# A change to a kernel

A Trainium2 kernel in Tile for eight cores. Each change is traced through the code before it is run; then its result is given, and at the end why.

## The reference

~~~python
import jax, jax.numpy as jnp
from jax import lax
import numpy as np
D_MODEL = 1024
BATCH = 1
SEQ = 1024
DEPTH = 1
N_META = 16
HEAD_DIM = 64
MIX_WIDTH = D_MODEL
W_A = MIX_WIDTH // 2
W_B = MIX_WIDTH - W_A
N_HEADS_A = W_A // HEAD_DIM
N_HEADS_B = W_B // HEAD_DIM
CONV_A_WIDTH = 3
CONV_B_WIDTH = 31
IN_PROJ_WIDTH = 3 * W_A + 2 * W_B
D_FF = ((8 * D_MODEL // 3 + 255) // 256) * 256
RMS_EPS = 1e-6
LN_EPS = 1e-5
kernel_name = "hybrid_shortconv_conformer_block"
def rms_norm(x, g):
    xf = x.astype(jnp.float32)
    y = xf * lax.rsqrt(jnp.mean(xf * xf, axis=-1, keepdims=True) + RMS_EPS)
    return (y * g.astype(jnp.float32)).astype(x.dtype)
def layer_norm(x, g, b):
    xf = x.astype(jnp.float32)
    mu = jnp.mean(xf, axis=-1, keepdims=True)
    var = jnp.mean(jnp.square(xf - mu), axis=-1, keepdims=True)
    y = (xf - mu) * lax.rsqrt(var + LN_EPS)
    return (y * g.astype(jnp.float32) + b.astype(jnp.float32)).astype(x.dtype)
def causal_depthwise_conv(u, w):
    k = w.shape[0]
    return lax.conv_general_dilated(
        u, w[:, None, :].astype(u.dtype),
        window_strides=(1,), padding=[(k - 1, 0)],
        dimension_numbers=("NWC", "WIO", "NWC"),
        feature_group_count=u.shape[-1])
def mixer(xn, w_in, conv_a_w, conv_b_w, conv_b_bias, ln_b_gain, ln_b_bias, w_out):
    h = jnp.einsum("btd,de->bte", xn, w_in)
    b_gate, c_gate, h_a, glu_val, glu_gate = jnp.split(
        h, [W_A, 2 * W_A, 3 * W_A, 3 * W_A + W_B], axis=-1)
    y_a = b_gate * causal_depthwise_conv(c_gate * h_a, conv_a_w)
    g = glu_val * jax.nn.sigmoid(glu_gate)
    z = causal_depthwise_conv(g, conv_b_w) + conv_b_bias.astype(g.dtype)
    y_b = jax.nn.silu(layer_norm(z, ln_b_gain, ln_b_bias))
    y = jnp.concatenate([y_a, y_b], axis=-1)
    return jnp.einsum("bte,ed->btd", y, w_out)
def swiglu(xn, w_gate, w_up, w_down):
    a = jnp.einsum("btd,df->btf", xn, w_gate)
    u = jnp.einsum("btd,df->btf", xn, w_up)
    return jnp.einsum("btf,fd->btd", jax.nn.silu(a) * u, w_down)
def setup_float32(seed: int = 0) -> dict:
    key = jax.random.key(0)
    ks = jax.random.split(key, 20)
    f32 = jnp.float32
    def nrm(k, shape, scale):
        return jax.random.normal(k, shape, f32) * scale
    def gain(k, n):
        return jnp.ones((DEPTH, n), f32) + 0.05 * jax.random.normal(k, (DEPTH, n), f32)
    return {
        "x": jax.random.normal(ks[0], (BATCH, SEQ, D_MODEL), f32),
        "meta_tokens": nrm(ks[1], (N_META, D_MODEL), 1.0),
        "pre_mix_norm": gain(ks[2], D_MODEL),
        "w_in": nrm(ks[3], (DEPTH, D_MODEL, IN_PROJ_WIDTH), D_MODEL ** -0.5),
        "conv_a_w": nrm(ks[4], (DEPTH, CONV_A_WIDTH, W_A), CONV_A_WIDTH ** -0.5),
        "conv_b_w": nrm(ks[5], (DEPTH, CONV_B_WIDTH, W_B), CONV_B_WIDTH ** -0.5),
        "conv_b_bias": nrm(ks[6], (DEPTH, W_B), 0.02),
        "ln_b_gain": gain(ks[7], W_B),
        "ln_b_bias": nrm(ks[8], (DEPTH, W_B), 0.02),
        "w_out": nrm(ks[9], (DEPTH, MIX_WIDTH, D_MODEL), MIX_WIDTH ** -0.5),
        "post_mix_norm": gain(ks[10], D_MODEL),
        "pre_ffn_norm": gain(ks[11], D_MODEL),
        "w_gate": nrm(ks[12], (DEPTH, D_MODEL, D_FF), D_MODEL ** -0.5),
        "w_up": nrm(ks[13], (DEPTH, D_MODEL, D_FF), D_MODEL ** -0.5),
        "w_down": nrm(ks[14], (DEPTH, D_FF, D_MODEL), D_FF ** -0.5),
        "post_ffn_norm": gain(ks[15], D_MODEL),
    }
def reference_float32(x, meta_tokens, pre_mix_norm, w_in, conv_a_w, conv_b_w, conv_b_bias,
              ln_b_gain, ln_b_bias, w_out, post_mix_norm, pre_ffn_norm,
              w_gate, w_up, w_down, post_ffn_norm):
    b = x.shape[0]
    meta = jnp.broadcast_to(meta_tokens[None].astype(x.dtype), (b, N_META, x.shape[-1]))
    h = jnp.concatenate([meta, x], axis=1)
    for l in range(DEPTH):
        mix = mixer(rms_norm(h, pre_mix_norm[l]), w_in[l], conv_a_w[l], conv_b_w[l],
                    conv_b_bias[l], ln_b_gain[l], ln_b_bias[l], w_out[l])
        h = h + rms_norm(mix, post_mix_norm[l])
        ff = swiglu(rms_norm(h, pre_ffn_norm[l]), w_gate[l], w_up[l], w_down[l])
        h = h + rms_norm(ff, post_ffn_norm[l])
    return h[:, N_META:, :]
_drawn_inputs = setup_float32
def setup_float32(seed=0):
    import zlib
    import numpy as np
    out = dict(_drawn_inputs(seed))
    spreads = {}
    factors = {'conv_b_bias': 3.372, 'ln_b_bias': 6.503}
    for name, (base, spread) in spreads.items():
        noise = np.random.default_rng([zlib.crc32(name.encode()), seed]).standard_normal(out[name].shape)
        drawn = base * np.exp(spread * noise) if base else spread * noise
        out[name] = __import__('jax').numpy.asarray(drawn.astype(out[name].dtype))
    for name, factor in factors.items():
        out[name] = (out[name] * factor).astype(out[name].dtype)
    return out
def setup_inputs():
    return {k: jnp.asarray(v).astype(jnp.bfloat16) for k, v in setup_float32(0).items()}
def reference(**inputs):
    out = reference_float32(**{k: v.astype(jnp.float32) for k, v in inputs.items()})
    return jax.tree.map(lambda v: v.astype(jnp.bfloat16), out)
~~~

## The kernel

This version passes the check below.

~~~python
import ml_dtypes
import numpy as np
import concourse.bass as bass
from concourse import mybir
from concourse.libnrt import logical_to_physical_core_id
from concourse.replica_groups import get_dma_mask_from_physical
BF = mybir.dt.bfloat16
F32 = mybir.dt.float32
I32 = mybir.dt.int32
ACT = mybir.ActivationFunctionType
ALU = mybir.AluOpType
RSQRT = ACT.Abs_reciprocal_sqrt
POOL = mybir.EngineType.Pool
SP = mybir.EngineType.SP
ACTE = mybir.EngineType.Activation
D = 1024
TOK = 128
META = 16
HALO = 32
NT = TOK + HALO
DFF = 1408
KT = D // 128
FT = DFF // 128
RMS_EPS = 1e-6
LN_EPS = 1e-5
ARMS = 256
def input_shard_spec():
    return {
        "w_gate": (None, None, "hbm"),
        "w_up": (None, None, "hbm"),
        "w_down": (None, "hbm", None),
    }
def core_of(arm, rank):
    logical = arm.logical - arm.logical % 8 + rank
    me = int(arm) % 128
    phys = logical_to_physical_core_id(logical, arm.node_id_4)
    return phys % 8, get_dma_mask_from_physical(me, phys)
def constants():
    p = np.arange(128)[:, None]
    ident = (p == np.arange(128)[None]).astype(np.float32)
    sel = np.zeros((128, 2, 34), np.float32)
    for pi in range(2):
        for m in range(32):
            k = 30 - (m - pi)
            if 0 <= k <= 30:
                sel[k, pi, m] = 0.5
        sel[31, pi, 32] = 1.0
        sel[32, pi, 33] = 1.0
    return np.concatenate([ident, sel.reshape(128, 68), np.zeros((128, 60))], axis=1).astype(ml_dtypes.bfloat16)
def kernel(tc, ins, outs):
    nc = tc.nc
    V, S, G, T = nc.vector, nc.scalar, nc.gpsimd, nc.tensor
    with (
        tc.manual_schedule(),
        tc.sbuf_pool(name="const", bufs=1) as cp,
        tc.sbuf_pool(name="wts", bufs=1) as wp,
        tc.sbuf_pool(name="act", bufs=1) as ap,
        tc.sbuf_pool(name="work", bufs=3) as kp,
        tc.sbuf_pool(name="tiny", bufs=4) as tp,
        tc.psum_pool(name="psum", bufs=8) as pp,
    ):
        def psum(shape, dt=F32):
            return pp.tile(shape, dt, tag="ps", name="ps")
        const_t = nc.inline_tensor(constants(), name="const_bf")
        cst = cp.tile([128, 256], BF, name="cst")
        ident = cst[:, 0:128]
        sel = cst[0:33, 128:196].rearrange("k (a m) -> k a m", a=2)
        made = cp.tile([128, 192], BF, name="made")
        ident2, blk = made[:, 0:64], made[:, 64:192]
        cmb = cp.tile([128, 256], F32, name="cmb")
        w_in = wp.tile([128, 5, KT, 512], BF, name="w_in", tag="early")
        w_in_src = ins["w_in"][0].rearrange("(k p) (s e) -> p s k e", p=128, s=5)
        w_out = wp.tile([128, KT, D], BF, name="w_out")
        w_out_src = ins["w_out"][0].rearrange("(k p) d -> p k d", p=128)
        w_g = wp.tile([128, KT, DFF], BF, name="w_g")
        w_u = wp.tile([128, KT, DFF], BF, name="w_u")
        gsrc = ins["w_gate"][0].rearrange("(k p) f -> p k f", p=128)
        usrc = ins["w_up"][0].rearrange("(k p) f -> p k f", p=128)
        xt = ap.tile([128, D], BF, name="xt")
        xhm = ap.tile([HALO, D], BF, name="xhm")
        V.memset(xhm[:], 0.0)
        x2 = ins["x"][0]
        ones = cp.tile([128, 128], BF, name="ones")
        V.memset(ones[:], 1.0)
        V.memset(blk, 0.0)
        for h in range(2):
            V.memset(blk[h * 64:(h + 1) * 64, h * 64:(h + 1) * 64], 1.0 / 512)
        for arm in tc.SwitchCoreId([SP], n=ARMS):
            r = arm.logical % 8
            nc.sync.dma_start(out=xt[:], in_=x2[r * TOK:(r + 1) * TOK, :])
        nc.sync.dma_start(out=w_in[:, 4, 0:2], in_=w_in_src[:, 4, 0:2])
        for arm in tc.SwitchCoreId([SP], n=ARMS):
            r = arm.logical % 8
            h = (r * TOK + (D - HALO)) % D
            if r:
                nc.sync.dma_start(out=xhm[:], in_=x2[h:h + HALO, :])
            else:
                nc.sync.dma_start(out=xhm[HALO - META:, :], in_=ins["meta_tokens"][:, :])
        eps = cp.tile([128, 2], F32, name="eps")
        V.memset(eps[:, 0:1], RMS_EPS)
        V.memset(eps[:, 1:2], LN_EPS)
        junk_a = cp.tile([128, 8], F32, name="junk_a")
        tables = []
        def act_table(fn):
            tables.append(fn)
            S.activation(junk_a[:, len(tables) - 1:len(tables)], eps[:, 0:1], fn)
        act_table(RSQRT)
        S.dma_start(out=cst[:], in_=const_t[:, :])
        prm = cp.tile([4, 512], BF, name="prm")
        S.dma_start(out=prm[3:4, :], in_=ins["ln_b_bias"][0:1, :])
        hg = [ap.tile([128, 512], BF, name=f"hg{o}") for o in range(2)]
        wbn = cp.tile([33, 512], BF, name="wbn")
        gns = cp.tile([8, 128], BF, name="gns")
        G.dma_start(out=gns[:], in_=ins["pre_mix_norm"][0].rearrange("(k p) -> k p", p=128))
        G.dma_start(out=wbn[0:31, :], in_=ins["conv_b_w"][0])
        G.dma_start(out=wbn[31:32, :], in_=ins["conv_b_bias"][0:1, :])
        G.dma_start(out=wbn[32:33, :], in_=ins["ln_b_gain"][0:1, :])
        G.dma_start(out=prm[0:3, :], in_=ins["conv_a_w"][0])
        gpm, gpr = [cp.tile([128, 512], BF, name=nm) for nm in ("gpm", "gpr")]
        for t, nm in ((gpm, "post_mix_norm"), (gpr, "pre_ffn_norm")):
            V.memset(t[:], 0.0)
            for h in range(2):
                G.dma_start(out=t[h * 64:(h + 1) * 64:32, :],
                            in_=ins[nm][0:1, h * 512:(h + 1) * 512].broadcast_to([2, 512]))
        for lo, hi in ((2, 4), (4, 8)):
            nc.sync.dma_start(out=w_in[:, 4, lo:hi], in_=w_in_src[:, 4, lo:hi])
        for s in (3, 1, 2, 0):
            for c in (slice(0, 256), slice(256, 512)):
                nc.sync.dma_start(out=w_in[:, s, :, c], in_=w_in_src[:, s, :, c])
        def halves(name, src, parts=2):
            t = cp.tile([128, D // parts], BF, name=name)
            for h in range(parts):
                n = 128 // parts
                nc.sync.dma_start(
                    out=t[h * n:(h + 1) * n, :],
                    in_=src[0:1, h * (D // parts):(h + 1) * (D // parts)].broadcast_to([n, D // parts]))
            return t
        for lo, hi in ((0, 4), (4, 6), (6, 8)):
            nc.sync.dma_start(out=w_out[:, lo:hi], in_=w_out_src[:, lo:hi])
        def ffn_loads(*cols):
            for lo, hi in cols:
                for w, src in ((w_g, gsrc), (w_u, usrc)):
                    for k in range(0, KT, 2):
                        nc.sync.dma_start(out=w[:, k:k + 2, lo:hi], in_=src[:, k:k + 2, lo:hi])
        ffn_loads((0, 256), (256, 512))
        ss0 = cp.tile([128, 4], F32, name="ss0")
        V.memset(ss0[:], 1.0)
        def keep_warm(n):
            warm = psum([128, 128])
            for _ in range(n):
                T.matmul(warm[:], ones[:], ones[:], start=True, stop=True)
        keep_warm(32)
        xn = ap.tile([128, D], BF, name="xn")
        junk1 = kp.tile([128, D], BF, tag="junk", name="junk", bufs=1)
        S.activation(junk1[:, 0:640], xt[:, 0:640], ACT.Square, accum_out=ss0[:, 0:1])
        V.scalar_tensor_tensor(out=xn[:, 0:384], in0=xt[:, 640:1024], scalar=1.0, in1=xt[:, 640:1024],
                               op0=ALU.mult, op1=ALU.mult, accum_out=ss0[:, 1:2])
        V.tensor_scalar(out=ss0[:, 2:3], in0=ss0[:, 1:2], scalar1=1.0 / D, scalar2=RMS_EPS,
                        op0=ALU.mult, op1=ALU.add)
        rs0 = cp.tile([128, 2], F32, name="rs0")
        gcol_ps = psum([128, 8])
        T.matmul(gcol_ps[:], gns[:], ident[0:8, 0:8], start=True, stop=True)
        keep_warm(1)
        gcol = cp.tile([128, 8], F32, name="gcol")
        S.activation(rs0[:, 0:1], ss0[:, 0:1], RSQRT, scale=1.0 / D, bias=ss0[:, 2:3])
        xhn = ap.tile([HALO, D], BF, name="xhn")
        for h in range(2):
            cs_ = slice(h * 512, (h + 1) * 512)
            V.tensor_scalar(out=xn[:, cs_], in0=xt[:, cs_], scalar1=rs0[:, 0:1], scalar2=None, op0=ALU.mult)
        V.tensor_copy(out=gcol[:], in_=gcol_ps[:])
        V.tensor_add(ident2, ident[:, 0:64], ident[:, 64:128])
        junk1 = kp.tile([128, D], BF, tag="junk", name="junk", bufs=1)
        S.activation(junk1[0:HALO, :], xhm[:], ACT.Square, accum_out=ss0[0:HALO, 3:4])
        S.activation(rs0[0:HALO, 1:2], ss0[0:HALO, 3:4], RSQRT, scale=1.0 / D, bias=eps[0:HALO, 0:1])
        xT = ap.tile([128, KT, NT], BF, name="xT")
        tps, tph = [psum([128, 2, 128]) for _ in range(4)], psum([128, KT, HALO])
        for k in range(KT):
            T.matmul(tps[k // 2][:, k % 2, :], xn[:, k * 128:(k + 1) * 128], ident, start=True, stop=True)
        for k in (0, 4):
            V.tensor_tensor(out=xT[:, k:k + 2, HALO:], in0=tps[k // 2][:],
                            in1=gcol[:, k:k + 2].unsqueeze(2).broadcast_to([128, 2, 128]), op=ALU.mult)
        for k in (2, 3, 6, 7):
            S.activation(xT[:, k, HALO:], tps[k // 2][:, k % 2, :], ACT.Copy, scale=gcol[:, k:k + 1])
        V.tensor_scalar(out=xhn[:], in0=xhm[:], scalar1=rs0[0:HALO, 1:2], scalar2=None,
                        op0=ALU.mult)
        tap = psum([128, 8, 34])
        def halo_T():
            for k in range(KT):
                T.matmul(tph[:, k, :], xhn[:, k * 128:(k + 1) * 128], ident[0:HALO, 0:HALO], start=True, stop=True)
            V.tensor_tensor(out=xT[:, :, 0:HALO], in0=tph[:], in1=gcol[:].unsqueeze(2).broadcast_to([128, KT, HALO]),
                            op=ALU.mult)
        toe = wp.tile([128, 8, 16, 2, 64], BF, name="toe", tag="toe")
        def build_toe(g, eng):
            eng.tensor_tensor(
                out=toe[:, g].rearrange("p j o (c d) -> p (j o) c d", d=2),
                in0=wt2[:, g].unsqueeze(2).broadcast_to([128, 32, 32, 2]),
                in1=ident2.rearrange("p (c d) -> p c d", d=2).unsqueeze(1).broadcast_to([128, 32, 32, 2]),
                op=ALU.mult,
            )
        def in_proj(sec, g, off):
            ps = psum([128, NT])
            for k in range(KT):
                T.matmul(ps[:, off:], w_in[:, sec, k, g * 128:(g + 1) * 128], xT[:, k, off:],
                         start=(k == 0), stop=(k == KT - 1))
            return ps
        gg = ap.tile([128, 8, NT // 2], BF, name="gg")
        gates = [psum([128, NT]) for _ in range(4)]
        pps = psum([128, 4, 4])
        pcol = cp.tile([128, 4, 4], F32, name="pcol")
        def gate(k, c, stop=False):
            for g in range(4):
                T.matmul(gates[g][:, c], w_in[:, 4, k, g * 128:(g + 1) * 128], xT[:, k, c],
                         start=(k == 0 and not stop), stop=stop)
        wt2 = cp.tile([128, 8, 32, 2], BF, name="wt2")
        zbias = cp.tile([128, 8], F32, name="zbias")
        lng = cp.tile([128, 8, 2], BF, name="lng")
        gd = cp.tile([128, 2, 8, 64], BF, name="gd")
        def taps():
            for pi in range(2):
                for g in range(8):
                    T.matmul(tap[pi * 64:(pi + 1) * 64, g, :], wbn[:, g * 64:(g + 1) * 64], sel[:, pi, :],
                             start=True, stop=True)
            S.copy(out=wt2[:], in_=tap[:, :, 0:32].unsqueeze(3).broadcast_to([128, 8, 32, 2]))
            S.copy(out=zbias[:].unsqueeze(2), in_=tap[:, :, 32:33])
            S.copy(out=lng[:], in_=tap[:, :, 33:34].broadcast_to([128, 8, 2]))
            for g in range(4):
                T.matmul(pps[:, g, :], prm[:, g * 128:(g + 1) * 128], ident[0:4, 0:4], start=True, stop=True)
            S.copy(out=pcol[:], in_=pps[:])
            act_table(ACT.Tanh)
        for k in range(4):
            gate(k, slice(HALO, NT))
        halo_T()
        taps()
        gate(4, slice(HALO, NT))
        gate(4, slice(0, HALO))
        for k in range(5, KT):
            gate(k, slice(0, NT))
        for k in range(3, -1, -1):
            gate(k, slice(0, HALO), k == 0)
        build_toe(6, G)
        build_toe(7, G)
        for h in range(2):
            G.tensor_copy(out=cmb[:, h * 64:(h + 1) * 64], in_=ident2)
        for a in range(4):
            r = slice(a * 32, (a + 1) * 32)
            G.tensor_copy(out=cmb[r, 128:256].rearrange("p (b c) -> p b c", b=4),
                          in_=ident[r, r].unsqueeze(1).broadcast_to([32, 4, 32]))
        xr = [ap.tile([128, 512], BF, name=f"xr{o}") for o in range(2)]
        xg = [ap.tile([128, 512], F32, name=f"xg{o}") for o in range(2)]
        gmr = ap.tile([128, 512], F32, name="gmr")
        for o in range(2):
            for h in range(2):
                G.tensor_copy(out=xr[o][h * 64:(h + 1) * 64, :],
                              in_=xt[o * 64:(o + 1) * 64, h * 512:(h + 1) * 512])
        th = []
        for g in range(4):
            t = ap.tile([128, NT], BF, name=f"th{g}")
            S.activation(t[:], gates[g][:], ACT.Tanh, scale=0.5)
            th.append(t)
        act_table(RSQRT)
        def glu_b(g):
            ps = in_proj(3, g, 0)
            for hh in range(2):
                rows = slice(hh * 64, (hh + 1) * 64)
                for p in range(2):
                    V.scalar_tensor_tensor(
                        out=gg[p * 64:(p + 1) * 64, 2 * g + hh, :],
                        in0=th[g][rows, p::2], scalar=1.0, in1=ps[rows, p::2],
                        op0=ALU.add, op1=ALU.mult)
        build_toe(0, V)
        build_toe(1, V)
        build_toe(2, V)
        for g in range(4):
            glu_b(g)
        build_toe(3, V)
        build_toe(4, V)
        cs = []
        A0 = HALO - 2
        for g in range(4):
            pc = in_proj(1, g, A0)
            t = ap.tile([128, NT], BF, name=f"cs{g}")
            S.copy(out=t[:, A0:], in_=pc[:, A0:])
            cs.append(t)
        z = ap.tile([128, 8, 64], BF, name="z")
        zq = ap.tile([128, 8, 64], BF, name="zq")
        NB = HALO // 2
        def conv(q):
            for g in ((0, 1, 2, 3) if q == 0 else (6, 7, 4, 5)):
                pz = psum([128, 64])
                for j in range(16):
                    T.matmul(pz[:], toe[:, g, j].rearrange("p o c -> p (o c)"),
                             gg[:, g, NB - j:NB - j + 64], start=(j == 0), stop=(j == 15))
                S.activation(z[:, g, :], pz[:], ACT.Identity, bias=zbias[:, g:g + 1])
        conv(0)
        build_toe(5, V)
        S.activation(zq[:, 0:4], z[:, 0:4], ACT.Square)
        ya = [ap.tile([128, TOK], F32, name=f"ca{g}") for g in range(4)]
        us = []
        for g in range(4):
            ph = in_proj(2, g, A0)
            u = kp.tile([128, NT], BF, tag="u", name="u", bufs=4)
            V.tensor_mul(u[:, A0:], cs[g][:, A0:], ph[:, A0:])
            us.append(u)
            if g in (1, 2):
                t = (gpm, gpr)[g - 1]
                V.stream_shuffle(t[:].bitcast(F32), t[:].bitcast(F32), [0] * 32)
            S.activation(ya[g][:], u[:, A0:NT - 2], ACT.Copy, scale=pcol[:, g, 0:1])
        G.tensor_mul(gmr[:], gpm[:], gpr[:])
        G.tensor_mul(xg[0][:], xr[0][:], gpr[:])
        conv(1)
        for gp in (0, 2):
            for j in (1, 2):
                for g in (gp, gp + 1):
                    V.scalar_tensor_tensor(out=ya[g][:], in0=us[g][:, A0 + j:NT - 2 + j], scalar=pcol[:, g, j:j + 1],
                                           in1=ya[g][:], op0=ALU.mult, op1=ALU.add)
        for p in range(2):
            V.tensor_tensor(
                out=gd[:, p].rearrange("q g (c d) -> q g c d", d=2),
                in0=ident[:, p * 64:(p + 1) * 64].rearrange("q (c d) -> q c d", d=2).unsqueeze(1)
                .broadcast_to([128, 8, 32, 2]),
                in1=lng[:].unsqueeze(2).broadcast_to([128, 8, 32, 2]), op=ALU.mult)
        S.activation(zq[:, 4:8], z[:, 4:8], ACT.Square)
        pst = psum([128, 2, 64])
        def stats(lo, hi):
            for g in range(lo, hi):
                T.matmul(pst[:, 0, :], blk, z[:, g, :], start=(g == 0), stop=(g == 7))
        def stats2(lo, hi):
            for g in range(lo, hi):
                T.matmul(pst2[:], blk, zq[:, g, :], start=(g == 0), stop=(g == 7))
        pst2 = psum([128, 64])
        yT = ap.tile([128, 8, TOK], BF, name="yT")
        pbs = []
        def b_proj(g):
            pb = psum([128, TOK])
            for k in range(KT):
                T.matmul(pb[:], w_in[:, 0, k, g * 128:(g + 1) * 128], xT[:, k, HALO:],
                         start=(k == 0), stop=(k == KT - 1))
            bs = kp.tile([128, TOK], BF, tag="bs", name="bs", bufs=4)
            return pb, bs
        def b_evac(g, pb, bs, eng):
            if eng is S:
                S.copy(out=bs[:], in_=pb[:])
            else:
                V.tensor_copy(out=bs[:], in_=pb[:])
            G.tensor_mul(yT[:, g, :], ya[g][:], bs[:])
        mu = pst[:, 0, :]
        m2 = ap.tile([128, 64], F32, name="m2")
        zc = ap.tile([128, 8, 64], F32, name="zc")
        var = ap.tile([128, 64], F32, name="var")
        rs = ap.tile([128, 64], F32, name="rs")
        zn = zq
        stats(0, 4)
        stats2(0, 4)
        b_evac(0, *b_proj(0), S)
        stats(4, 8)
        stats2(4, 8)
        S.activation(m2[:], mu, ACT.Square)
        V.tensor_sub(var[:], pst2[:], m2[:])
        V.tensor_scalar(out=var[:], in0=var[:], scalar1=0.0, scalar2=None, op0=ALU.max)
        V.tensor_sub(zc[:], z[:], mu.unsqueeze(1).broadcast_to([128, 8, 64]))
        pb1 = b_proj(1)
        S.activation(rs[:], var[:], RSQRT, bias=eps[:, 1:2])
        act_table(ACT.Silu)
        b_evac(1, *pb1, V)
        pb2, pb3 = b_proj(2), b_proj(3)
        for gp in range(2):
            g4 = slice(gp * 4, (gp + 1) * 4)
            V.tensor_mul(zn[:, g4, :], zc[:, g4, :], rs[:].unsqueeze(1).broadcast_to([128, 4, 64]))
            if gp == 0:
                b_evac(2, *pb2, V)
        b_evac(3, *pb3, V)
        def shuffle(gp):
            zs = psum([128, 2, 2, 64])
            for j in range(2):
                for p in range(2):
                    for hh in range(2):
                        g = (gp * 2 + j) * 2 + hh
                        T.matmul(zs[hh * 64:(hh + 1) * 64, j, p, :], gd[:, p, g, :], zn[:, g, :],
                                 start=True, stop=True)
            for j in range(2):
                g = gp * 2 + j
                S.activation(yT[:, 4 + g, :].rearrange("c (t p) -> c t p", p=2),
                             zs[:, j].rearrange("c p t -> c t p"), ACT.Silu, bias=pcol[:, g, 3:4])
        late = wp.tile([128, 5 * KT * 512], BF, name="late", tag="early")
        w_d = late[:, 0:FT * D].rearrange("p (i d) -> p i d", i=FT)
        aT = late[:, FT * D:FT * (D + 256)].rearrange("p (i t) -> p i t", i=FT)
        rest = late[:, FT * (D + 256):FT * (D + 256) + 6144]
        hres = [rest[:, o * 1024:(o + 1) * 1024].bitcast(F32) for o in range(2)]
        mixr = [rest[:, 2048 + o * 1024:3072 + o * 1024].bitcast(F32) for o in range(2)]
        mixg = [rest[:, 4096 + o * 512:4608 + o * 512] for o in range(2)]
        mixs = [rest[:, 5120 + o * 512:5632 + o * 512] for o in range(2)]
        dsrc = ins["w_down"][0].rearrange("(k p) d -> p k d", p=128)
        HTo = ap.tile([128, 2, 4, 2, 64], BF, name="HTo")
        HTp = ap.tile([128, 2, 4, 2, 64], BF, name="HTp")
        rp0 = ap.tile([128, 512], BF, name="rp0")
        rpq = [ap.tile([128, 256], BF, name=f"rpq{o}") for o in range(2)]
        got = wp.tile([128, 4, 8, 256], BF, name="got", tag="toe")
        got0 = got[:, 0:2].rearrange("p a r c -> p (a r c)").rearrange("p (r c) -> p r c", r=8)
        gotq = [got[:, 2], got[:, 3]]
        r2c = ap.tile([128, 2], F32, name="r2c")
        r2p = ap.tile([128, 2], F32, name="r2p")
        shared = [HTp, r2p, rp0, *rpq, got]
        with tc.collective(replica_groups=[list(range(8))], shared_outs=[t[:] for t in shared], sems=10) as cc:
            own, reads = cc.sems[9], []
            def to_pair(dst, src, sem):
                reads.append(src)
                for arm in tc.SwitchCoreId([POOL], n=ARMS):
                    pnc, mask = core_of(arm, (arm.logical % 8) ^ 1)
                    cc.remote_dma(dst, src, remote_sem=sem, pid=pnc, routing_id=arm.pa.rid, dma_engine_mask=mask,
                                  local_sem=own)
                cc.wait_inc(sem, 16, acquire=[dst])
            def out_proj(ps, o, ks):
                for k in ks:
                    for h in range(2):
                        T.matmul(ps[h * 64:(h + 1) * 64, :], yT[:, k, o * 64:(o + 1) * 64],
                                 w_out[:, k, h * 512:(h + 1) * 512], start=(k == 0), stop=(k == KT - 1))
            def tiny(nm):
                return tp.tile([128, 1], F32, tag=nm, name=nm, bufs=4)
            def sumsq(src, n=512, ss=None):
                junk = kp.tile([128, D], BF, tag="junk", name="junk", bufs=1)
                ss = tiny("ss")[:] if ss is None else ss
                S.activation(junk[:, :n], src, ACT.Square, accum_out=ss)
                return ss
            def combine(ss, four=False):
                pt = psum([128, ss.shape[-1]])
                T.matmul(pt[:], cmb[:, 128:256] if four else cmb[:, 0:128], ss, start=True, stop=True)
                return pt
            def inv_root(pt, r=None):
                r = tp.tile([128, pt.shape[-1]], F32, tag="r", name="r", bufs=4) if r is None else r
                S.activation(r[:], pt[:], RSQRT, scale=1.0 / D, bias=eps[:, 0:1])
                return r
            mix = [psum([128, 512]) for o in range(2)]
            V.memset(mixr[0][0:1, 0:1], 0.0)
            halfc = [slice(0, 256), slice(256, 512)]
            r1 = [tiny("r1") for _ in range(2)]
            def post_norm(o, ss):
                V.tensor_mul(mixr[o][:, halfc[0]], mix[o][:, halfc[0]], gmr[:, halfc[0]])
                pt = combine(ss)
                inv_root(pt, r1[o])
                V.tensor_mul(mixr[o][:, halfc[1]], mix[o][:, halfc[1]], gmr[:, halfc[1]])
                if o == 0:
                    G.tensor_mul(xg[1][:], xr[1][:], gpr[:])
                for c in halfc:
                    V.scalar_tensor_tensor(out=hg[o][:, c], in0=mixr[o][:, c], scalar=r1[o][:], in1=xg[o][:, c],
                                           op0=ALU.mult, op1=ALU.add)
            def transposed(o, hc):
                ps = psum([128, 2, 2, 64])
                for kk in range(2):
                    c = (hc * 2 + kk) * 128
                    T.matmul(ps[:, kk].rearrange("p h t -> p (h t)"), hg[o][:, c:c + 128], ident,
                             start=True, stop=True)
                if o == hc:
                    V.tensor_copy(out=HTo[:, o, hc * 2:hc * 2 + 2], in_=ps[:])
                else:
                    S.copy(out=HTo[:, o, hc * 2:hc * 2 + 2], in_=ps[:])
            def send_half(o):
                to_pair(HTp[:, o], HTo[:, o], cc.sems[o])
            out_proj(mix[0], 0, [0])
            shuffle(0)
            out_proj(mix[0], 0, [1])
            shuffle(1)
            act_table(RSQRT)
            out_proj(mix[0], 0, (2, 4, 5, 3))
            out_proj(mix[1], 1, [0])
            out_proj(mix[0], 0, (6, 7))
            ss = sumsq(mix[0][:])
            out_proj(mix[1], 1, range(1, 5))
            post_norm(0, ss)
            out_proj(mix[1], 1, range(5, 8))
            ss = sumsq(mix[1][:])
            transposed(0, 0)
            transposed(0, 1)
            send_half(0)
            def gate_up(tiles, H, o=None, js=(0, 1), ks=((0, 1, 4, 5, 2, 3, 6, 7),)):
                base = 128 * (H is HTp)
                for j in js:
                    w = (w_g, w_u)[j]
                    for kk in ks:
                        for i in tiles:
                            ps = early[i] if i < EARLY else late_ps[i]
                            for k in kk:
                                if o is None:
                                    rhs, dst = H[:, :, k % 4, k // 4, :], ps[:, j, base:base + 128]
                                else:
                                    rhs, dst = H[:, o, k % 4, k // 4, :], ps[:, j, base + o * 64:base + (o + 1) * 64]
                                T.matmul(dst, w[:, k, i * 128:(i + 1) * 128], rhs, start=(k == 0), stop=(k == 7))
            kparts = ((0, 1, 4, 5), (2, 3, 6, 7))
            late_ps = {}
            r2b = ap.tile([128, 256], F32, name="r2b")
            aus = {}
            def glu_a(i, ps):
                t = kp.tile([128, 2, 256], F32, tag="au", name="au", bufs=3)
                V.tensor_mul(t[:], ps[:], r2b[:].unsqueeze(1).broadcast_to([128, 2, 256]))
                sg = kp.tile([128, 256], BF, tag="sg", name="sg")
                S.activation(sg[:], t[:, 0, :], ACT.Silu)
                aus[i] = (sg, t)
            def glu_b2(i):
                sg, t = aus.pop(i)
                V.tensor_mul(aT[:, i, :], sg[:], t[:, 1, :])
            def glu(i, ps):
                glu_a(i, ps)
                if i:
                    glu_b2(i - 1)
            def row_of(col):
                w = kp.tile([128, 128], F32, tag="bc", name="bc", bufs=2)
                V.tensor_scalar(out=w[:], in0=ones[:], scalar1=col, scalar2=0.5, op0=ALU.mult, op1=ALU.mult)
                return w
            def spread(w, dst):
                T.matmul(dst, w[:], cmb[:, 0:64], start=True, stop=True)
            EARLY = 4
            early = [psum([128, 2, 256]) for _ in range(EARLY)]
            post_norm(1, ss)
            gate_up((0, 1), HTo, 0, ks=kparts)
            for o in range(2):
                S.copy(out=mixs[o], in_=mix[o][:])
            gate_up([2], HTo, 0, [0])
            transposed(1, 0)
            transposed(1, 1)
            send_half(1)
            gate_up([3], HTo, 0, [0])
            G.memset(w_g[0:1, 0, 512:513], 0.0)
            ffn_loads((512, 768), (768, 1024), (1024, 1408))
            ssb = cp.tile([128, 2], F32, name="ssb")
            for o in range(2):
                V.tensor_mul(mixg[o], mixs[o], gpm[:])
                V.scalar_tensor_tensor(out=hres[o], in0=mixg[o], scalar=r1[o][:], in1=xr[o][:],
                                       op0=ALU.mult, op1=ALU.add)
                sumsq(hres[o], ss=ssb[:, o:o + 1])
            gate_up((0, 1), HTo, 1, ks=kparts)
            for o in (0, 1):
                gate_up((2, 3), HTo, o, [1])
            gate_up((2, 3), HTo, 1, [0])
            gate_up([0], HTp, 0)
            gate_up([1], HTp, 0)
            inv_root(combine(ssb[:]), r2c)
            act_table(ACT.Silu)
            to_pair(r2p[:], r2c[:], cc.sems[8])
            G.memset(w_d[0:1, 0, 0:1], 0.0)
            for lo, hi in ((0, 2), (2, 4), (4, 6), (6, 8), (8, 10), (10, 11)):
                nc.sync.dma_start(out=w_d[:, lo:hi], in_=dsrc[:, lo:hi])
            gpf = halves("gpf", ins["post_ffn_norm"])
            gpq = halves("gpq", ins["post_ffn_norm"], 4)
            gate_up([0], HTp, 1)
            gate_up([1], HTp, 1)
            gate_up([2], HTp)
            rows_ps = psum([128, 256])
            spread(row_of(r2c[:, 0:1]), rows_ps[:, 0:64])
            spread(row_of(r2c[:, 1:2]), rows_ps[:, 64:128])
            gate_up([3], HTp)
            spread(row_of(r2p[:, 0:1]), rows_ps[:, 128:192])
            spread(row_of(r2p[:, 1:2]), rows_ps[:, 192:256])
            S.copy(out=r2b[:], in_=rows_ps[:])
            for i in range(EARLY):
                glu(i, early[i])
            for i in range(EARLY, FT):
                late_ps[i] = psum([128, 2, 256])
                gate_up([i], HTo)
                gate_up([i], HTp)
                glu(i, late_ps.pop(i))
            glu_b2(FT - 1)
            act_table(RSQRT)
            hq = [ap.tile([128, 256], F32, name=f"hq{o}") for o in range(2)]
            for o in range(2):
                for q in range(4):
                    src = (q // 2) * 64 + o * 32
                    G.tensor_copy(out=hq[o][q * 32:(q + 1) * 32, :],
                                  in_=hres[1][src:src + 32, (q % 2) * 256:(q % 2 + 1) * 256])
            def down(t0, parts, extra=None, midway=None, when=6):
                n, w = 128 // parts, D // parts
                ps = psum([128, w])
                for i in range(FT):
                    for q in range(parts):
                        T.matmul(ps[q * n:(q + 1) * n, :], aT[:, i, t0:t0 + n], w_d[:, i, q * w:(q + 1) * w],
                                 start=(i == 0), stop=(i == FT - 1 and extra is None), tile_position=(0, q * n))
                    if i == when and midway is not None:
                        midway()
                if extra is not None:
                    for q in range(parts):
                        T.matmul(ps[q * n:(q + 1) * n, :], ident[:, q * n:(q + 1) * n], extra[:],
                                 start=False, stop=True, tile_position=(0, q * n))
                return ps
            def partial(ps, t0, dst, sem):
                part = ap.tile([128, ps.shape[-1]], BF, name=f"part{t0}")
                V.tensor_copy(out=part[:], in_=ps[:])
                to_pair(dst[:], part[:], sem)
                return part
            pid2 = nc.partition_id(engines=[SP, ACTE, POOL])
            def norm_a(ps, g):
                w = g.shape[-1]
                ss = sumsq(ps[:], w)
                fg = kp.tile([128, 512], F32, tag="fg", name="fg", bufs=2)
                V.tensor_mul(fg[:, :w], ps[:], g[:])
                return ss, fg
            def norm_b(pt, fg, res, got, sem):
                w = res.shape[-1]
                r = inv_root(pt)
                fin = ap.tile([128, w], BF, name=f"fin{sem}")
                V.scalar_tensor_tensor(out=fin[:], in0=fg[:, :w], scalar=r[:], in1=res[:],
                                       op0=ALU.mult, op1=ALU.add)
                for arm in tc.SwitchCoreId([POOL], n=ARMS):
                    rank = arm.logical % 8
                    pnc, mask = core_of(arm, 0)
                    if rank == 0:
                        G.tensor_copy(out=got[:, 0, :], in_=fin[:])
                        cc.wait_inc(cc.sems[sem], sum(bin(core_of(arm, r)[1]).count("1") for r in range(1, 8)),
                                    acquire=[got[:]])
                    else:
                        cc.remote_dma(got[:, rank, :], fin[:], remote_sem=cc.sems[sem], pid=pnc,
                                      routing_id=arm.pa.rid, dma_engine_mask=mask, local_sem=own)
                return fin
            pts = {}
            partial(down(128, 2), 0, rp0, cc.sems[2])
            p0 = down(0, 2, rp0)
            ss, fg0 = norm_a(p0, gpf)
            def mid0():
                pts[0] = combine(ss)
            p = down(192, 4, None, mid0)
            fin0 = norm_b(pts[0], fg0, hres[0], got0, 5)
            part1 = partial(p, 64, rpq[0], cc.sems[3])
            part2 = partial(down(224, 4), 96, rpq[1], cc.sems[4])
            p1 = down(64, 4, rpq[0])
            ss, fg1 = norm_a(p1, gpq)
            def mid1():
                pts[1] = combine(ss, True)
            p2 = down(96, 4, rpq[1], mid1, 4)
            fin1 = norm_b(pts[1], fg1, hq[0], gotq[0], 6)
            ss, fg2 = norm_a(p2, gpq)
            fin2 = norm_b(combine(ss, True), fg2, hq[1], gotq[1], 7)
            for arm in tc.SwitchCoreId([POOL], n=ARMS):
                n = 0 if arm.logical % 8 == 0 else bin(core_of(arm, 0)[1]).count("1")
                cc.wait_inc(own, len(reads) * 16 + 3 * n, block_collective=True,
                            acquire_for_writing=[*reads, *([f[:] for f in (fin0, fin1, fin2)] if n else [])])
        rows = outs[0][0].rearrange("(r t) d -> t r d", t=TOK)
        with tc.If(pid2 == 0):
            for h, eng in enumerate((nc.sync, S)):
                eng.dma_start(out=rows[0:64, :, h * 512:(h + 1) * 512], in_=got0[h * 64:(h + 1) * 64])
            for o, engines in enumerate(((nc.sync, S), (nc.sync, S))):
                r0 = 64 + o * 32
                for q in range(4):
                    engines[q % 2].dma_start(out=rows[r0:r0 + 32, :, q * 256:(q + 1) * 256],
                                             in_=gotq[o][q * 32:(q + 1) * 32])
~~~

## The check

Each version is built for the chip and then run in the instruction-level simulator with its race detector on. The run must end, and the outputs must be finite and agree with the reference within bounds. A version can fail by a data race, a semaphore race, a deadlock, NaN or inf, wrong values, a read of memory that it has not written, or a refusal by the build. The simulator fills memory that was never written with NaN and refuses most reads of bytes that still belong to an earlier tile. Tile gives a tile its slot at its first write; tiles of one tag take their slots in the order in which the code first writes them, while other ready work may be reordered; a deadlock over slots is found when the kernel is built.

## Change 1, to the kernel above

~~~diff
--- before.py
+++ after.py
@@ -1,5 +1,3 @@
-import ml_dtypes
-import numpy as np
 import concourse.bass as bass
 from concourse import mybir
 from concourse.libnrt import logical_to_physical_core_id
@@ -35,18 +33,6 @@
     me = int(arm) % 128
     phys = logical_to_physical_core_id(logical, arm.node_id_4)
     return phys % 8, get_dma_mask_from_physical(me, phys)
-def constants():
-    p = np.arange(128)[:, None]
-    ident = (p == np.arange(128)[None]).astype(np.float32)
-    sel = np.zeros((128, 2, 34), np.float32)
-    for pi in range(2):
-        for m in range(32):
-            k = 30 - (m - pi)
-            if 0 <= k <= 30:
-                sel[k, pi, m] = 0.5
-        sel[31, pi, 32] = 1.0
-        sel[32, pi, 33] = 1.0
-    return np.concatenate([ident, sel.reshape(128, 68), np.zeros((128, 60))], axis=1).astype(ml_dtypes.bfloat16)
 def kernel(tc, ins, outs):
     nc = tc.nc
     V, S, G, T = nc.vector, nc.scalar, nc.gpsimd, nc.tensor
@@ -61,10 +47,9 @@
     ):
         def psum(shape, dt=F32):
             return pp.tile(shape, dt, tag="ps", name="ps")
-        const_t = nc.inline_tensor(constants(), name="const_bf")
-        cst = cp.tile([128, 256], BF, name="cst")
-        ident = cst[:, 0:128]
-        sel = cst[0:33, 128:196].rearrange("k (a m) -> k a m", a=2)
+        ident = cp.tile([128, 128], BF, name="ident")[:]
+        sel = cp.tile([33, 2, 34], BF, name="sel")
+        half = cp.tile([33, 64], BF, name="half")
         made = cp.tile([128, 192], BF, name="made")
         ident2, blk = made[:, 0:64], made[:, 64:192]
         cmb = cp.tile([128, 256], F32, name="cmb")
@@ -82,6 +67,7 @@
         x2 = ins["x"][0]
         ones = cp.tile([128, 128], BF, name="ones")
         V.memset(ones[:], 1.0)
+        V.memset(half[:], 0.5)
         V.memset(blk, 0.0)
         for h in range(2):
             V.memset(blk[h * 64:(h + 1) * 64, h * 64:(h + 1) * 64], 1.0 / 512)
@@ -105,7 +91,6 @@
             tables.append(fn)
             S.activation(junk_a[:, len(tables) - 1:len(tables)], eps[:, 0:1], fn)
         act_table(RSQRT)
-        S.dma_start(out=cst[:], in_=const_t[:, :])
         prm = cp.tile([4, 512], BF, name="prm")
         S.dma_start(out=prm[3:4, :], in_=ins["ln_b_bias"][0:1, :])
         hg = [ap.tile([128, 512], BF, name=f"hg{o}") for o in range(2)]
@@ -116,6 +101,13 @@
         G.dma_start(out=wbn[31:32, :], in_=ins["conv_b_bias"][0:1, :])
         G.dma_start(out=wbn[32:33, :], in_=ins["ln_b_gain"][0:1, :])
         G.dma_start(out=prm[0:3, :], in_=ins["conv_a_w"][0])
+        def pick(out, src, pattern, base):
+            G.affine_select(out=out, in_=src, pattern=pattern, compare_op=ALU.is_equal, fill=0.0, base=base,
+                            channel_multiplier=1)
+        pick(ident, ones[:], [[-1, 128]], 0)
+        pick(sel[:, :, 0:32], half[:].rearrange("k (a m) -> k a m", a=2), [[-1, 2], [1, 32]], -30)
+        for m, row in ((32, 31), (33, 32)):
+            pick(sel[:, :, m:m + 1], ones[0:33, 0:2].unsqueeze(2), [[0, 2], [0, 1]], -row)
         gpm, gpr = [cp.tile([128, 512], BF, name=nm) for nm in ("gpm", "gpr")]
         for t, nm in ((gpm, "post_mix_norm"), (gpr, "pre_ffn_norm")):
             V.memset(t[:], 0.0)
@@ -149,7 +141,7 @@
             warm = psum([128, 128])
             for _ in range(n):
                 T.matmul(warm[:], ones[:], ones[:], start=True, stop=True)
-        keep_warm(32)
+        keep_warm(28)
         xn = ap.tile([128, D], BF, name="xn")
         junk1 = kp.tile([128, D], BF, tag="junk", name="junk", bufs=1)
         S.activation(junk1[:, 0:640], xt[:, 0:640], ACT.Square, accum_out=ss0[:, 0:1])
~~~

### Trace

1. Hunks in order.
   - The numpy and ml_dtypes imports and `constants()` go.
   - `cst` [128,256] is replaced by tiles `ident` [128,128], `sel` [33,2,34] and `half` [33,64].
   - `V.memset(half[:], 0.5)` is added.
   - The ScalarE-queue DMA of `cst` goes.
   - Four `G.affine_select` calls, made through `pick`, write `ident` and `sel`.
   - `keep_warm(32)` becomes `keep_warm(28)`.
   - No PSUM tag, semaphore or collective line changes.

2. Names. `np.` and `ml_dtypes` occurred only inside `constants()`. `ident` is now an access pattern through `[:]`, so `ident[0:8, 0:8]`, `ident[r, r]` and `ident[:, p * 64:(p + 1) * 64]` still slice a [128,128] view. `sel` is now a tile, and its only reader uses `sel[:, pi, :]`, which gives [33,34]. Both uses are well formed.

3. Space, in bytes per partition.
   - Weights: 40960 + 16384 + 2·22528 + 32768 = 135168.
   - Const pool before the change: about 11368.
   - Act pool: about 47120.
   - Work: junk 2048, u 1280, bs 1024, au 6144, sg 1536, bc 1024, fg 4096, together 17152. Tiny: 3·4·32 = 384.
   - The sum is about 211,200, against about 208 KiB.
   - The change removes 512 and adds 256 + 136 + 128 = 520, so +8, or a few tens with padding. The slack is over 1 KiB and the base is known to build, so space closes.

4. Who writes before the reads? `ones` and `half` are filled by VectorE memsets placed before the picks. `ident` is written whole: 128 partitions by pattern count 128. `sel[:, :, 0:32]` covers columns 0..31, and the loop `((32, 31), (33, 32))` covers columns 32 and 33, for both `a`. All 34 columns on 33 partitions are written. The first reader of `ident` is the `gcol_ps` matmul and the first reader of `sel` is `taps()`, both later in program order. Tile draws the VectorE to GpSimd and GpSimd to TensorE dependencies from tile accesses. Nothing unwritten is read, and no edge is missing.

5. Engine legality. The picks run on GpSimd with SBUF operands only, all bf16, starting at partition 0. Shapes: `half[:]` rearranged with a=2 gives [33,2,32], equal to the output and the pattern counts 2 and 32. `ones[0:33, 0:2].unsqueeze(2)` is [33,2,1], equal to `[[0, 2], [0, 1]]`. No PSUM operand appears. The Trainium skill does not say more about this instruction.

6. GpSimd neighbours. The Trainium skill's GPSIMD reference warns that consecutive Pool instructions are not a barrier between Q7 cores. Does one pick read what a different core wrote? Each pick reads `ones` or `half`, which VectorE wrote, and the three `sel` picks write disjoint columns. Later GpSimd readers such as `G.tensor_copy(out=cmb[r, 128:256]...)` read `ident` in the same partitions they write, so each core reads its own output. `G.dma_start` calls around the picks touch `gns`, `wbn`, `prm`, `gpm` and `gpr`, none of them written by a pick. No hazard here.

7. Values of `ident`. The expression is base + p − m = p − m. Equality with zero keeps 1.0 and otherwise fills 0. At p=0 this keeps m=0, at p=77 m=77, at p=127 m=127. It is the identity.

8. Values of the bias and gain columns. The expression is p − 31 for column 32 and p − 32 for column 33, for both `a`. Rows 31 and 32 receive 1.0, the same as before.

9. Values of the taps. The expression is k − a + m − 30 = 0, so k = 30 − (m − a), the old formula. First trip a=0, m=0: k=30. Middle a=0, m=15: k=15. Last a=0, m=31: k=−1, no row. a=1, m=31: k=0. What of a=1, m=0? Here k=31. The old code had `if 0 <= k <= 30` and left that entry zero. The new source `half` holds 0.5 on row 31 too, and the later picks touch only columns 32 and 33, so `sel[31, 1, 0]` = 0.5. This entry differs from the old constants.

10. Follow it. Row 31 of `wbn` is `conv_b_bias`. `tap[64:128, g, 0]` becomes 0.5·bias instead of 0, and `wt2` carries it into `toe[64:128, g, 0, 0]`, that is j=0, output parity 0, input parity 1. An even output token t gains bias·g(t+1), where `gg` holds 2·glu. At the last even column this reads token 127 of the core, index `NB + 63` = 79 of 80, in bounds. Odd tokens are untouched. The result stays finite.

11. Size. The bias has spread 0.02·3.372 ≈ 0.067, and the term is 0.067·0.54 ≈ 0.036 against z of about 0.54, so 6.7% on even tokens. After layer norm and silu (slope rms near 0.58) the error is about 0.039 on half the mix width, whose overall rms is near 0.82: about 3.3% of mix. Added to x and carried through the FFN, the output of rms near 1.7 is off by about 2.4% on even tokens and 1.7% over all. Omitting the bias entirely would give an error roughly 2.6 times this. The numeric bound of the check is not printed, so whether 1.7% crosses it stays open.

12. `keep_warm(28)` issues 28 matmuls with start and stop into one `warm` tile that nobody reads. It only alters PE timing. The removed DMA took its own completion wait with it, and every reader of that data now waits on GpSimd.

13. Weighing. No race, deadlock, unwritten read or build refusal follows from the lines. The single deviation is `sel[31, 1, 0]` = 0.5, certain on every schedule and small: about 1.7% of the output. It is the riskiest point, and no line closes it; only the looseness of the bounds can. The forecast leans narrowly to a pass with a degraded but tolerated error, with wrong values the close alternative.

Verdict before the run: it passes the check (chance of passing: 54 in 100).

### Result

The version gave wrong values.

~~~text
AssertionError: relative error 2.257249e-02 > 2e-2
assert 0.02257248591332452 < 0.02
~~~

## Trying a fix

Step 9 found it: `sel[31, 1, 0]` holds 0.5, so `conv_b_bias` enters a tap. Step 11 put that near 1.7%; the message gives 2.257249e-02 against 2e-2. The tap columns need rows 31 and 32 zero, so the pick must stop at row 30.

~~~diff
--- before.py
+++ after.py
@@ -69,4 +69,5 @@
         V.memset(ones[:], 1.0)
         V.memset(half[:], 0.5)
+        V.memset(sel[:], 0.0)
         V.memset(blk, 0.0)
         for h in range(2):
@@ -106,5 +107,5 @@
                             channel_multiplier=1)
         pick(ident, ones[:], [[-1, 128]], 0)
-        pick(sel[:, :, 0:32], half[:].rearrange("k (a m) -> k a m", a=2), [[-1, 2], [1, 32]], -30)
+        pick(sel[0:31, :, 0:32], half[0:31, :].rearrange("k (a m) -> k a m", a=2), [[-1, 2], [1, 32]], -30)
         for m, row in ((32, 31), (33, 32)):
             pick(sel[:, :, m:m + 1], ones[0:33, 0:2].unsqueeze(2), [[0, 2], [0, 1]], -row)
~~~

The memset leaves rows 31 and 32 of columns 0 to 31 at zero, and the pick writes only k from 0 to 30, so `sel` equals the old constants. The memset and the picks overlap, but Tile orders those writes through the tile's accesses. Both operands start at partition 0 and no space is added. The remaining risk is a second, smaller numeric difference that this one hid, which the other picks do not show. Chance of passing: 93 in 100.

The patched version passed the check.

The pass confirms that clearing the stray tap brings the error within the bound, and it showed no second fault. The two lines were tested together, and the patched version was not run on a chip. The patch cures the fault, at the price of one more VectorE memset. "must stop at row 30" is too strong: zeros in rows 31 and 32 of `half` would also do.

## Why change 1 failed

The deciding rule is arithmetic in the code: a pick keeps its source wherever the expression is zero, on every row that it spans. Before the change, `if 0 <= k <= 30` in `constants()` kept the taps off row 31. `half` carries no such guard, and row 31 of `wbn` is the bias. A chip would compute the same wrong taps (not run).

The trace in hindsight. Steps 9 and 10 reached the defect and followed it correctly. Step 11 and the weighing in step 13 went wrong. Step 11 treated 1.7% as the figure to compare with the bound. It let the FFN pass a relative error through unchanged, although `jnp.einsum("btf,fd->btd", jax.nn.silu(a) * u, w_down)` multiplies two perturbed factors. It also left out the bf16 rounding that the passing kernel already carries. With an FFN branch error near 3.4% beside the 3.3% on mix, the same rough estimate gives about 2.7% on even tokens and 1.9% over all, before rounding.

Step 13 then said that "only the looseness of the bounds can" excuse the term, and still forecast a pass. The removed guard was lost on every core and every schedule, and nothing printed supported a loose bound.

Step 6 also gave a false reason, with no effect on the result. In a Pool compute instruction the Q7 cores are counted from the operand's start partition, so `G.tensor_copy(out=cmb[r, 128:256]...)` with `r` starting at 32, 64 or 96 reads rows of `ident` that other cores wrote. What makes those reads safe is that `build_toe(6, G)` comes first and waits for `ident2`, which VectorE made from the finished `ident`.

To carry over. When a host-built constant is replaced by an affine predicate, check the predicate on every row and column of the written region against the old range guard, especially rows that hold other data. A certain stray coefficient should not be waved through on a rough error estimate that omits later amplification and existing rounding.
